# A change to a kernel

A Trainium2 kernel in Tile. Each change is traced through the code before it is run; then its result is given, and at the end why.

## The inputs

From the reference program:

~~~python
D_MODEL = 1024
BATCH = 1
SEQ = 512
DEPTH = 1
DEC_BATCH = 8
DEC_SEQ = 8
PAST_LEN = 4096
PAGE_SIZE = 128
CHUNK = 128
GM_WIDTH = D_MODEL
GM_GROUPS = 8
GM_GROUP_DIM = GM_WIDTH // GM_GROUPS
RET_HEADS = 8
RET_DK = D_MODEL // RET_HEADS
RET_DV = 2 * RET_DK
RET_QK = RET_HEADS * RET_DK
RET_V = RET_HEADS * RET_DV
D_FF = 2816
N_MOD = 9
EPS = 1e-6
ROPE_BASE = 10000.0
IN_SIZES = (GM_WIDTH, GM_WIDTH, RET_QK, RET_QK, RET_V, RET_V, D_MODEL, D_MODEL)
IN_COLS = sum(IN_SIZES)
SPLIT_POINTS = tuple(int(s) for s in np.cumsum(IN_SIZES)[:-1])
kernel_name = "hybrid_gmlp_retention_macaron_adaln_step"
_drawn_inputs = setup_inputs
def setup_inputs(seed: int = 0) -> dict:
    key = jax.random.key(seed)
    ks = jax.random.split(key, 32)
    f32 = jnp.float32
    def nrm(k, shape, scale):
        return jax.random.normal(k, shape, f32) * scale
    def gain(k, shape):
        return 1.0 + 0.02 * jax.random.normal(k, shape, f32)
    return {
        "x_prompt": nrm(ks[0], (BATCH, SEQ, D_MODEL), 1.0),
        "x_sample": nrm(ks[1], (DEC_BATCH, DEC_SEQ, D_MODEL), 1.0),
        "state_ret": nrm(ks[2], (DEPTH, DEC_BATCH, RET_HEADS, RET_DK, RET_DV), 0.5),
        "c_prompt": nrm(ks[3], (BATCH, D_MODEL), 1.0),
        "c_sample": nrm(ks[4], (DEC_BATCH, D_MODEL), 1.0),
        "w_ada": nrm(ks[5], (DEPTH, D_MODEL, N_MOD * D_MODEL), 0.5 * D_MODEL ** -0.5),
        "b_ada": nrm(ks[6], (DEPTH, N_MOD * D_MODEL), 0.01),
        "n1_g": gain(ks[7], (DEPTH, D_MODEL)),
        "w1_gate": nrm(ks[8], (DEPTH, D_MODEL, D_FF), D_MODEL ** -0.5),
        "w1_up": nrm(ks[9], (DEPTH, D_MODEL, D_FF), D_MODEL ** -0.5),
        "w1_down": nrm(ks[10], (DEPTH, D_FF, D_MODEL), D_FF ** -0.5),
        "nm_g": gain(ks[11], (DEPTH, D_MODEL)),
        "w_in": nrm(ks[12], (DEPTH, D_MODEL, IN_COLS), D_MODEL ** -0.5),
        "gm_ln_g": gain(ks[13], (DEPTH, GM_WIDTH)),
        "gm_ln_b": nrm(ks[14], (DEPTH, GM_WIDTH), 0.01),
        "gm_ws": nrm(ks[15], (DEPTH, GM_GROUPS, CHUNK, CHUNK), CHUNK ** -0.5),
        "gm_bs": gain(ks[16], (DEPTH, GM_GROUPS, CHUNK)),
        "w_a": nrm(ks[17], (DEPTH, GM_WIDTH, D_MODEL), GM_WIDTH ** -0.5),
        "w_b": nrm(ks[18], (DEPTH, RET_V, D_MODEL), RET_V ** -0.5),
        "w_o": nrm(ks[19], (DEPTH, D_MODEL, D_MODEL), D_MODEL ** -0.5),
        "n2_g": gain(ks[20], (DEPTH, D_MODEL)),
        "w2_gate": nrm(ks[21], (DEPTH, D_MODEL, D_FF), D_MODEL ** -0.5),
        "w2_up": nrm(ks[22], (DEPTH, D_MODEL, D_FF), D_MODEL ** -0.5),
        "w2_down": nrm(ks[23], (DEPTH, D_FF, D_MODEL), D_FF ** -0.5),
        "final_g": gain(ks[24], (D_MODEL,)),
    }
def setup_inputs(seed=0):
    import zlib
    import numpy as np
    out = dict(_drawn_inputs(seed))
    spreads = {}
    factors = {'n1_g': 8.0,
     'gm_ln_g': 20.668,
     'gm_ln_b': 43.274,
     'gm_bs': 172.276,
     'n2_g': 23.904,
     'final_g': 23.395,
     'w_b': 3.228}
    for name, (base, spread) in spreads.items():
        noise = np.random.default_rng([zlib.crc32(name.encode()), seed]).standard_normal(out[name].shape)
        drawn = base * np.exp(spread * noise) if base else spread * noise
        out[name] = __import__('jax').numpy.asarray(drawn.astype(out[name].dtype))
    for name, factor in factors.items():
        out[name] = (out[name] * factor).astype(out[name].dtype)
    return out
~~~

## The kernel

This version passes the check below. Parts that the changes do not touch are left out, as marked.

~~~python
from contextlib import ExitStack
import concourse.bass as bass
import concourse.tile as tile
from concourse import bass_utils, mybir
from concourse.masks import make_identity
from concourse._compat import with_exitstack
F32 = mybir.dt.float32
F32R = mybir.dt.float32r
AF = mybir.ActivationFunctionType
ALU = mybir.AluOpType
PSUM = bass.MemoryType.PSUM
DRAM = bass.MemoryType.DRAM
P = 128
D = 1024
KC = D // P
# ... lines 16 to 32 left out
GROUPS = (5, 6, 5, 6)
INTO = 28
MID = 45
HALF = (slice(0, H), slice(H, T))
PART = (slice(0, 320), slice(320, T))
PW = (320, T - 320)
BEGIN = """
xt0 xt1 xc0 xt2 xc1 xt3 xc2 xt4 xc3 s5 xt5 xc4 r5 r50 r51 r52 xt6 dg xc5 xt7 xc6 rw xS xc7
rr xr0 xr3 mm0 xr2 M0 tr0 xr1 mm1 m0 nh0 s0 M1 nl0 b00 tr1 b01 m1 wh0 tx0 b10 s1 b11 wl0
N11h0 N11h1 N11l0 N1h0 N11l1 mm2 tx1 N1l0 N1h1 h0a0 T2a1 M2 N1l1 nh1 T2a0 wh1 nl1 tr2 sn0
h1a0 m2 wl1 b20 b21 s2 B21h2 T2b0 B22h2 h0a1 B21l2 T2h0 N3c0 N4c0 N3h0 T2l0 N4h0 N3l0 mm3
B22l2 sn1 N4l0 M3 tr3 h1a1 m3 b30 s3 b31 B21h3 N3c1 p2ah B21l3 T2b1 h0b1 B22h3 p2al p2bh
T2h1 N3h1 N4c1 B22l3 N4h1 p2S h0b0 T2l1 p2U p2bl p2Sh N3l1 h1b0 p2V N4l1 p2Sl e0s0 e0s1 e0m0
e0m1 h1b1 e1a0 p2Uh e1t0 e1s0 p2Ul e1m0 Gh0 P1 e1a1 e1t1 e1s1 Gl0 P2 e1m1 P1s Gh1 Gl1 P5 P6
P5s P6s
"""
INTO_MIX = """
D00 D01 rs00 Wh2 sp00 sq00 ad00 Wl2 D10 rs01 px0 Wh3 sq01 ad01 Wl3 D11 sp01 rs10 sp10 sq10
ad10 Wh6 D20 rs11 Wl6 px1 sq11 sp11 ad11 D21 Wh4 rs20 sq20 Wl4 sp20 ad20 D30 rs21 Wh5 px2
sq21 Wl5 sp21 ad21 D40 rs30 sq30 sp30 ad30 Wh7 Wl7 D50 rs40 sq40 sp40 nh0 ad40 D60 rs50
sq50 nl0 sp50 ad50 wh0 D70 rs60 sq60 sp60 wl0 ad60 D31 rs70 sq70 nh1 sp70 ad70 nl1 D41 rs31
px3 sq31 sp31 rd0 wh1 D51 ad31 rq0 rs41 px4 q00 sq41 wl1 q10 sp41 ad41 q20 D61 rs51 px5 x00 sq51
sp51 ad51 D71 x10 b000 b010 x20 b100 x30 b110 N11h0 rs71 N11h1 rs61 px7 b210 N11l0 px6
sq71 N11l1 sq61 sp61 sp71 b300 ad61 h0a0 b310 b200 ad71 B21h3 B21h2 B21l3 B21l2 rd1 sn0 h0a1
rq1 q01 q11 q21 x01 h0b0 x11 b01 b00 s0 b11 s1 b10 tx0 sn1 tx1 N1h0 x21 h0b1 N1h1 N1l0 N1l1
b20 x31 b21 T2a1 b31 b30 h1a0 s3 e0s1 s2 B22h3 N3c1 B22h2 T2b1 N3h1 B22l2 p2bh T2h1 B22l3
h1a1 p2ah p2bl T2l1 e0s0 e0m0 p2al e0m1 N3l1 h1b0 p2S N4c1 p2U N4h1 T2a0 p2Sh P1 e1t0 T2b0
e1m0 p2Sl T2h0 h1b1 e1a0 T2l0 e1s0 P1s p2V N3c0 p2Uh P2 N4c0 N3h0 p2Ul N4h0 P5 e1a1 N3l0
N4l0 P6 P5s e1s1 N4l1 e1t1 P6s
e1m1
"""
INTO_FFN2 = """
W00 W01 Wh2 rs00 sq00 ad00 Wl2 W10 Wh3 rs01 px0 Wl3 sq01 ad01 W11 Wh4 rs10 sq10 Wl4 ad10 W20
Wh5 rs11 px1 Wl5 sq11 ad11 W21 Wh6 rs20 sq20 Wl6 ad20 W30 Wh7 rs21 px2 sq21 Wl7 ad21 W31
rs30 nh0 sq30 nl0 ad30 W40 rs31 wh0 px3 sq31 wl0 ad31 W50 rs40 nh1 sq40 nl1 ad40 W60 rs50
wh1 sq50 wl1 ad50 W70 rs60 sq60 ad60 W41 rs70 sq70 ad70 rd0 rs41 W51 rq0 px4 q00 sq41 q10
ad41 q20 x10 x00 b100 W61 b110 rs51 b010 x20 px5 N11h1 x30 sq51 b000 N11l1 ad51 b300 N11h0
W71 rs61 b310 N11l0 px6 b200 B21h3 sq61 B21l3 b210 ad61 B21h2 h0a1 rs71 B21l2 px7 sq71 ad71
rd1 sn1 h0a0 rq1 p2bh q01 q11 p2bl q21 x01 h0b1 sn0 x11 b00 s0 b01 b10 s1 b11 tx0 tx1 N1h0
# ... lines 72 to 78 stand in the diff
    nc = tc.nc
    PE, DVE, ACT, POOL = nc.tensor, nc.vector, nc.scalar, nc.gpsimd
    cst = ctx.enter_context(tc.tile_pool(name="cst", bufs=1))
    tp = ctx.enter_context(tc.tile_pool(name="tp", bufs=1))
    pp = ctx.enter_context(tc.tile_pool(name="pp", bufs=8, space=PSUM))
    dr = ctx.enter_context(tc.tile_pool(name="dr", bufs=1, space=DRAM))
    wp = ctx.enter_context(tc.tile_pool(name="wp", bufs=1))
    places = ExitStack()
    def lines(home, shape, **kw):
        n = 1
        for d in shape[1:]:
            n *= d
        t = home.tile([shape[0], -(-n // 16) * 16], F32, **kw)[:, 0:n]
        if len(shape) == 3:
            t = t.rearrange("p (a b) -> p a b", b=shape[2])
        if len(shape) == 4:
            t = t.rearrange("p (a b c) -> p a b c", b=shape[2], c=shape[3])
        return t
    count = [0]
    def nm(s):
        count[0] += 1
        return f"{s}_{count[0]}"
    now = {"wraw": None, "slu": None}
    turn = [0, 0]
    def pool(stack, name, side="left"):
        return stack.enter_context(tc.tile_pool(name=nm(name), bufs=1, side=side, reuse_waits="tile"))
    pool(ctx, "line", "right").tile([P, 24], F32, name="line")
    now["xa"], now["xs1"] = pool(places, "xa"), pool(places, "xs1")
    now["sn"], now["whs"] = pool(places, "sn"), pool(places, "whs")
    def slot(shape, dt=F32):
        turn[1] += 1
        if now["slu"] and turn[1] % (NSLOT + NSLOT2) < NSLOT2:
            return now["slu"].tile(shape, dt, tag="c", name=nm("c"), bufs=NSLOT2)
        return now["sl"].tile(shape, dt, tag="c", name=nm("c"), bufs=now["slots"])
    def nine(home, shape, dt=F32R):
        return now[home].tile(shape, dt, tag="x", name=nm(home), bufs=4 if home == "xa" else 3)
    def nine_w(shape):
        room = 9 * 256 - shape[1] * shape[2] * shape[3]
        return set_in(now["xs1"], shape, room, MID, tag="x", name=nm("xw"), bufs=3)
# ... lines 118 to 120 left out
        return pp.tile([P, 512], F32, tag="ps", name=nm("ps"), bufs=8)
    def set_in(home, shape, room=INTO, at=INTO, **kw):
# ... lines 123 to 125 left out
        t = home.tile([P, n + room], F32R, **kw)[:, at:at + n]
# ... lines 127 to 129 left out
    def raw4(shape):
        turn[0] += 1
        own = now["wraw"] is not None and turn[0] % 4 == 0
        return (now["wraw"] if own else wp).tile(
            [P] + shape, F32, tag="wraw", name=nm("wraw"), bufs=1 if own else 3
        )
    def whl(shape, at=INTO):
        small = len(shape) == 3 and shape[1] == 1
        tag = "whs" if small else "whl"
        return set_in(
            now["whs"] if small else wp, [P] + shape, 64, at + 32 if small else at,
            tag=tag, name=nm(tag), bufs=1 if small else 4,
        )
    def load_raw(src, k0, kc, c0, cols):
        raw = raw4([kc, cols])
        nc.sync.dma_start(
            out=raw, in_=src[k0 * P:(k0 + kc) * P, c0:c0 + cols].rearrange("(k p) c -> p k c", p=P)
        )
        return raw
    def high_low(shape, at=INTO):
        t = whl([2] + shape, at)
        return t[:, 0], t[:, 1]
    def split_w(raw, eng=None, at=INTO):
        hi, lo = high_low(list(raw.shape[1:]), at)
        ACT.copy(out=hi, in_=raw)
        now["lo"] = (eng or DVE).tensor_tensor(out=lo, in0=raw, in1=hi.bitcast(F32), op=ALU.subtract)
        return hi, lo
    def load_w(src, k0, kc, c0, cols, eng=None, at=INTO):
        return split_w(load_raw(src, k0, kc, c0, cols), eng, at)
    def split(hi, lo, src):
        ACT.copy(out=hi, in_=src)
        DVE.tensor_tensor(out=lo, in0=src, in1=hi.bitcast(F32), op=ALU.subtract)
    def run(order, steps):
        traced = nc.cur_bb.bb.instructions
        first = traced[-1]
        for s in order.split():
            steps.pop(s)()
        assert not steps, steps
        at = next(k for k in reversed(range(len(traced))) if traced[k] is first)
# ... lines 169 to 178 left out
    def in_order(insts):
        for p, q in zip(insts, insts[1:]):
            tc.add_manual_dep(
                q.ins, p.ins.name,
                mybir.DependencyInfo(mybir.DependencyClass.NoSync, mybir.DependencyReason.DATA),
                reason="order on one engine",
            )
# ... lines 186 to 209 left out
    xs = [xall[:, c] for c in range(KC)]
    def x2(p):
        return xall[:, 2 * p:2 * p + 2]
    now["hl"] = pool(hreg, "hl", "right")
    now["wraw"] = adas = pool(ffn1, "raw")
# ... lines 215 to 217 left out
    now["ada"], now["M"] = ada_tile, lambda: ada_tile()[:, 0]
# ... lines 219 to 225 left out
    POOL.memset(with_ones, 1.0)
    POOL.tensor_copy(out=onesr, in_=with_ones)
    epsT = lines(cst, [P, 1], name="epsT")
    POOL.memset(epsT, EPS)
# ... lines 230 to 232 left out
    POOL.memset(cs, 0.0)
    xtok = {}
    ss = lines(cst, [P, 2, NT], name="ss")
    POOL.memset(ss, 1.0)
# ... lines 237 to 247 left out
    DVE.tensor_copy(out=cs[:, :, 0:9], in_=psc[:, 0:72].rearrange("p (k c) -> p k c", c=9))
# ... lines 249 to 253 left out
    def ada_copy(ps):
        M = now["M"]()
# ... lines 256 to 268 left out
        DVE.tensor_tensor(out=dst, in0=t if len(dst.shape) == 3 else t.rearrange("p (m j) c -> p m j c", m=2),
                          in1=bias, op=ALU.add)
# ... lines 271 to 274 left out
    def ada_strip(s, pause=0.0):
        ps = bank()
        for kk in range(2):
            ws = [now["ada"]() for _ in range(2)]
# ... lines 279 to 333 left out
    def scaled(idx, f):
        t = lines(cst, [P, KC, 9], tag="gate", name=nm("gate"), bufs=1)
        DVE.tensor_scalar(out=t, in0=mT[:, idx * 8:(idx + 1) * 8, :], scalar1=f, scalar2=None, op0=ALU.mult)
        return t
    def bl(ap):
# ... lines 339 to 341 left out
    class Norm:
        def __init__(self, eng=POOL):
            self.eng, self.all = eng, None
# ... lines 345 to 347 left out
                self.all = tp.tile([P, T], F32, tag="all", name=nm("all"), bufs=1)
# ... lines 349 to 353 left out
        def sum(self, h):
            t = self.t[h].pop(0)
            if self.n[h]:
                (DVE if self.n[h] == KC - 1 else self.eng).tensor_tensor(
# ... lines 358 to 381 left out
    def resid(x, ps, c, h, g):
# ... lines 383 to 387 left out
        if h == 1:
            u = tp.tile([P, NS], F32, tag="s", name=nm("s"), bufs=3)
            DVE.tensor_tensor(out=bl(u), in0=bl(ps[:, w:PW[h]]), in1=bc(g[:, c, 1:9]), op=ALU.mult)
            return lambda: POOL.tensor_tensor(out=x[:, NP:T], in0=x[:, NP:T], in1=u, op=ALU.add)
# ... lines 392 to 396 left out
        ps = bank() if ps is None else ps
# ... lines 398 to 427 left out
    class Operands:
# ... lines 429 to 462 left out
        def lo(self, name, j):
            (hi, lo), src = (t[:, 2 * j:2 * j + 2] for t in op(name)), self.src(name, j)
            if name == "N11":
                DVE.scalar_tensor_tensor(
                    out=lo, in0=src, scalar=-1.0, in1=hi.bitcast(F32), op0=ALU.mult, op1=ALU.subtract
                )
            else:
                DVE.tensor_tensor(out=lo, in0=src, in1=hi.bitcast(F32), op=ALU.subtract)
        def tx(self, j):
# ... lines 472 to 474 left out
            else:
                self.t[j] = now["hl"].tile([P, 2, H], F32, tag="g", name=nm("tx"), bufs=2)
            DVE.tensor_tensor(out=self.t[j], in0=b11, in1=b12, op=ALU.subtract)
        def sums(self, name, j):
            b11, b12, b21, b22 = self.blocks(j)
            out, x, y, o = {
                "T2a": (b11, b11, b12, ALU.subtract), "T2b": (b11, b11, b22, ALU.add),
                "N3c": (b12, b12, b22, ALU.subtract), "N4c": (b21, b21, b11, ALU.subtract),
            }[name]
            DVE.tensor_tensor(out=out, in0=x, in1=y, op=o)
    def operand_steps(O):
        st = {}
        for j in range(2):
            for n in ("T2", "N3", "N4", "N1"):
                st[f"{n}h{j}"] = lambda n=n, j=j: O.hi(n, j)
                st[f"{n}l{j}"] = lambda n=n, j=j: O.lo(n, j)
            for n in ("B21", "B22"):
                st[f"{n}h{j + 2}"] = lambda n=n, j=j: O.hi(n, j)
                st[f"{n}l{j + 2}"] = lambda n=n, j=j: O.lo(n, j)
            st[f"N11h{j}"] = lambda j=j: O.hi("N11", j)
            st[f"N11l{j}"] = lambda j=j: O.lo("N11", j)
# ... lines 496 to 513 left out
    def pair_steps(p, greg):
        st = {}
        def G(i, f):
            if now.get("slf") is not greg:
                greg.close()
                now["sl"], now["slots"], now["slf"] = pool(greg, "slf", "right"), FSLOT, greg
            f(i)
        for i in range(2):
            for n, f in (("nh", "nh"), ("nl", "nl"), ("wh", "wh"), ("wl", "wl"), ("h0a", "h0a"), ("sn", "snaps"),
                         ("h1a", "h1a"), ("h0b", "h0b"), ("h1b", "h1b"), ("e0s", "e0s"), ("e0m", "e0m"),
                         ("e1a", "e1a"), ("e1s", "e1s"), ("e1t", "e1t"), ("e1m", "e1m")):
                st[f"{n}{i}"] = lambda i=i, f=f: getattr(p[i], f)()
            st[f"Gh{i}"] = lambda i=i: G(i, lambda i: p[i].finish_hi())
            st[f"Gl{i}"] = lambda i=i: G(i, lambda i: p[i].finish_lo())
        for n in ("p2ah", "p2al", "p2bh", "p2bl", "p2S", "p2Sh", "p2Sl", "p2U", "p2V", "p2Uh", "p2Ul"):
            st[n] = lambda n=n: getattr(p[2], n[2:])()
        for n, f in (("P1", "p1"), ("P2", "p2"), ("P5", "p5"), ("P6", "p6"), ("P1s", "p1s"), ("P5s", "p5s"), ("P6s", "p6s")):
            st[n] = lambda f=f: getattr(p[2], f)()
        return st
    def prod(ps, w, x, fresh):
        (wh, wl), (xh, xl) = w, x
        for j in range(4):
            for z, (s, m) in enumerate(((wh, xh), (wh, xl), (wl, xh))):
                PE.matmul(
                    ps[:, :H], lhsT=s[:, j * P:(j + 1) * P], rhs=m[:, j, :],
                    start=fresh and j == 0 and z == 0, stop=j == 3 and z == 2, skip_group_check=True,
                )
        tick(cost(4))
    def snap(ps, t=None):
        if t is None:
            t = now["sn"].tile([P, H], F32, tag="sn", name=nm("sn"), bufs=3)
        ACT.copy(out=t, in_=ps[:, :H])
        return t
    class Weights:
        def put_hi(self, names, src, neg=False):
            hl = whl([2, len(names), 512])
            if neg:
                ACT.activation(out=hl[:, 0], in_=src, func=AF.Copy, scale=-1.0)
            else:
                ACT.copy(out=hl[:, 0], in_=src)
            self.hl[names] = hl, src, neg
        def put_lo(self, names):
            hl, src, neg = self.hl[names]
            if neg:
                now["lo"] = DVE.scalar_tensor_tensor(
                    out=hl[:, 1], in0=src, scalar=-1.0, in1=hl[:, 0].bitcast(F32), op0=ALU.mult, op1=ALU.subtract
                )
            else:
# ... lines 562 to 567 stand in the diff
                out=dst, in_=src[z * 4 * P:(z + 1) * 4 * P, c0:c0 + P].rearrange("(k p) c -> p k c", p=P)
            )
# ... lines 570 to 577 stand in the diff
        def __init__(self, cols, n):
            self.cols, self.n, self.g, self.w, self.hl, self.raw = cols, n, None, {}, {}, []
            for z in range(2):
                t = raw4([2, 4, P])
                for i in range(2):
                    self.block_of(t[:, i], i, z)
                self.raw.append(t.rearrange("p m k c -> p m (k c)"))
        def nh(self):
            self.put_hi(("n11", "n21"), self.raw[0], True)
        def nl(self):
            self.put_lo(("n11", "n21"))
        def wh(self):
            self.put_hi(("a12", "a22"), self.raw[1])
        def wl(self):
            self.put_lo(("a12", "a22"))
        def h0a(self):
            self.A = [bank() for _ in range(2)]
            for ps, w in zip(self.A, ("n11", "n21")):
                prod(ps, self.w[w], op("N11"), True)
        def snaps(self):
            self.s = [snap(ps, half() if self.n and i else None) for i, ps in enumerate(self.A)]
        def h1a(self):
            self.D = [bank() for _ in range(2)]
            for ps, w in zip(self.D, ("n11", "n21")):
                prod(ps, self.w[w], op("N1"), True)
        def h0b(self):
            for ps, w in zip(self.A, ("a12", "a22")):
                prod(ps, self.w[w], op("B21"), False)
        def h1b(self):
            for ps, w in zip(self.D, ("a12", "a22")):
                prod(ps, self.w[w], op("B22"), False)
        def e0s(self):
            self.g = self.g or self.gated()
            ACT.activation(out=self.g[:, HALF[0]], in_=self.A[0][:, :H], func=AF.Silu)
        def e0m(self):
            g = self.g[:, HALF[0]]
            DVE.tensor_tensor(out=g, in0=self.A[1][:, :H], in1=g, op=ALU.mult)
        def e1a(self):
            self.g = self.g or self.gated()
            DVE.tensor_tensor(out=self.g[:, HALF[1]], in0=self.D[0][:, :H], in1=self.s[0], op=ALU.add)
        def e1s(self):
            ACT.activation(out=self.g[:, HALF[1]], in_=self.g[:, HALF[1]], func=AF.Silu)
        def e1t(self):
            self.t = half()
            DVE.tensor_tensor(out=self.t, in0=self.D[1][:, :H], in1=self.s[1], op=ALU.add)
        def e1m(self):
            g = self.g[:, HALF[1]]
# ... lines 625 to 631 stand in the diff
            self.p, self.q = (t.rearrange("p m k c -> p m (k c)") for t in (self.p, self.q))
        def ah(self):
            self.put_hi(("a11", "a22"), self.p)
        def al(self):
            self.put_lo(("a11", "a22"))
# ... lines 637 to 643 stand in the diff
        def U(self):
            DVE.tensor_tensor(out=self.p[:, 0], in0=self.p[:, 1], in1=self.p[:, 0], op=ALU.add)
# ... lines 646 to 661 stand in the diff
        def p1s(self):
            self.s1 = snap(self.A)
        def p2(self):
            self.C = bank()
            prod(self.C, self.w["a12"], op("B21"), True)
        def e2(self):
            self.g = self.gated()
            g = self.g[:, HALF[0]]
            DVE.tensor_tensor(out=g, in0=self.C[:, :H], in1=self.s1, op=ALU.subtract)
            ACT.activation(out=g, in_=g, func=AF.Silu)
        def p5(self):
            self.D = bank()
            prod(self.D, self.w["s1"], op("N1"), True)
        def p5s(self):
            self.s5 = snap(self.D)
        def p6(self):
            prod(self.A, self.w["s2"], op("T2"), False)
        def p6s(self):
            self.s2 = snap(self.A)
        def p3(self):
            prod(self.D, self.w["s4"], op("B22"), False)
            g = self.g[:, HALF[1]]
            DVE.tensor_tensor(out=g, in0=self.D[:, :H], in1=self.s2, op=ALU.subtract)
            ACT.activation(out=g, in_=g, func=AF.Silu)
        def p7(self):
            prod(self.A, self.w["s3"], op("N3"), False)
            self.t = half()
            DVE.tensor_tensor(out=self.t, in0=self.A[:, :H], in1=self.s5, op=ALU.subtract)
        def e7(self):
            g = self.g[:, HALF[1]]
            DVE.tensor_tensor(out=g, in0=g, in1=self.t, op=ALU.mult)
        def p4(self):
            prod(self.A, self.w["a22"], op("N4"), False)
            g = self.g[:, HALF[0]]
            DVE.tensor_tensor(out=g, in0=self.A[:, :H], in1=g, op=ALU.mult)
            self.finish_hi()
            self.finish_lo()
    class Plain2(Plain):
        def __init__(self, cols, n, out, post):
            super().__init__(cols, n)
# ... lines 702 to 714 left out
    class Pair2(Pair):
        def __init__(self, cols, out, post):
            super().__init__(cols)
            self.out, self.post = out, post
        def less(self, i, h, ps, t):
            out = self.out(i, h)
            DVE.tensor_tensor(out=out, in0=ps[:, :H], in1=t, op=ALU.subtract)
            self.post(i, h, out)
        def e2(self):
            self.less(0, 0, self.C, self.s1)
        def p3(self):
            prod(self.D, self.w["s4"], op("B22"), False)
            self.less(0, 1, self.D, self.s2)
# ... lines 728 to 733 left out
    held = []
    def behind():
        while held:
            held.pop(0)()
    def stream(p, begun=False):
        if not begun:
            p.splits()
            p.p1()
            p.p1s()
            p.p2()
        behind()
        p.e2()
        if not begun:
            p.p5()
            p.p5s()
            p.p6()
            p.p6s()
        p.p3()
        p.p7()
        held.append(p.p4)
    class Down:
        def __init__(self, wd, f0, n, home):
            self.wd, self.f0, self.n, self.home = wd, f0, n, home
            self.raw, self.w = {}, {}
        def load(self, c):
            if c not in self.raw:
                self.raw[c] = load_raw(self.wd, self.f0, self.n, c * P, P)
        def hi(self, c):
            self.load(c)
            hl = self.home(c, [P, 2, self.n, P])
            ACT.copy(out=hl[:, 0], in_=self.raw[c])
            self.w[c] = hl[:, 0], hl[:, 1]
        def lo(self, c):
            hi, lo = self.w[c]
            DVE.tensor_tensor(out=lo, in0=self.raw[c], in1=hi.bitcast(F32), op=ALU.subtract)
        def __getitem__(self, c):
            if c not in self.w:
                self.hi(c)
                self.lo(c)
            return self.w[c]
    def home_wd(c, shape):
# ... lines 775 to 781 stand in the diff
            if i < FC:
# ... lines 783 to 788 stand in the diff
                p[i].e2()
            if i in ends:
                gi = ends.index(i)
                f0, n = i - GROUPS[gi], GROUPS[gi]
                W = Down(wd, f0, n, home if i == FC else home_wd)
                W[0]
                W[1]
            if i > 2:
                p[i - 1].p4()
                G.append(p[i - 1].G)
            if 2 < i < FC:
                p[i].p5()
                p[i].p5s()
                p[i].p6()
                p[i].p6s()
            if i == FC:
                held = {}
                for c, h in LAST[:3]:
                    held[c, h] = proj(W[c], G, h, kc=n, ks=range(n - 1))
                def product(c, h):
                    if (c, h) in held:
                        return proj(W[c], G, h, kc=n, ks=[n - 1], ps=held[c, h])
                    return proj(W[c], G, h, kc=n)
                last_down(W, product)
            elif i in ends:
                for c, h in PLAIN:
                    resid_all(xs[c], proj(W[c], G, h, kc=n), c, h, gate())
                    tick(cost(n))
                G = []
            if i < FC:
                p[i].p3()
                p[i].p7()
                p[i].e7()
    w1 = a["w1_gate"][0], a["w1_up"][0]
    a1 = lines(cst, [P, KC, 9], tag="gain", name="a1", bufs=2)
    parts = [First(0), First(1)]
    def cols(w, f):
        return (w[0], f * P), (w[1], f * P)
    pairs = {0: Plain(cols(w1, 0), 0)}
    parts.append(First(2))
    pairs[1] = Plain(cols(w1, 1), 1)
    parts.append(First(3))
    pairs[2] = Pair(cols(w1, 2))
    junk = ada_tile()
    for i in range(2):
        for n in range(NT):
            m = P if n < 4 else NS
            ACT.activation(
                out=junk[0:m, i], in_=xtok[n, i], func=AF.Square, accum_out=ss[0:m, i, n:n + 1]
            )
    psS = bank()
    psX = {}
    def turn_x(c):
# ... lines 842 to 851 left out
    rowr = tp.tile([P, T], F32, tag="all", name="rowr", bufs=1)
# ... lines 853 to 880 left out
    steps = {**operand_steps(Late()), **pair_steps(pairs, greg)}
    for c in range(KC):
        steps[f"xt{c}"] = lambda c=c: turn_x(c)
        steps[f"xc{c}"] = lambda c=c: DVE.tensor_copy(out=xs[c][:, 0:NP], in_=psX[c])
    steps["s5"] = lambda: DVE.tensor_tensor(out=s5, in0=ss[:, 0], in1=ss[:, 1], op=ALU.add)
    steps["r5"] = lambda: ACT.activation(out=r5, in_=s5, func=AF.Abs_reciprocal_sqrt, scale=1.0 / D, bias=epsT)
    steps["r50"] = lambda: DVE.scalar_tensor_tensor(
        out=t5, in0=r5, scalar=-0.5 / D, in1=r5, op0=ALU.mult, op1=ALU.mult)
    steps["r51"] = lambda: DVE.scalar_tensor_tensor(
        out=t5, in0=s5, scalar=D * EPS, in1=t5, op0=ALU.add, op1=ALU.mult)
    steps["r52"] = lambda: DVE.scalar_tensor_tensor(out=r5, in0=t5, scalar=1.5, in1=r5, op0=ALU.add, op1=ALU.mult)
    steps["dg"], steps["rw"], steps["rr"] = diagonals, rows, rows_out
    steps["xS"] = lambda: DVE.tensor_copy(
        out=xall[:, :, NP:T], in_=psS[:, 0:KC * NS].rearrange("p (c t) -> p c t", c=KC))
    for p in range(4):
        steps[f"mm{p}"], steps[f"M{p}"], steps[f"tr{p}"], steps[f"m{p}"] = (
            parts[p].mm, parts[p].copy, parts[p].turn, parts[p].add)
        steps[f"xr{p}"] = lambda p=p: O1().x(p, rowr, slice(0, T))
        for c in range(2):
            steps[f"b{p}{c}"] = lambda p=p, c=c: O1().b(2 * p + c, slice(0, NP))
    run(BEGIN, steps)
# ... lines 902 to 919 left out
    def stream_slots():
        if "stream" not in now:
            greg.close()
            hreg.close()
            now["stream"] = now["sl"], now["slots"] = pool(ffn1, "sls"), SSLOT
    class Kept:
# ... lines 926 to 934 left out
        def post(self, i, h, src):
# ... lines 936 to 940 left out
            if not self.left[i]:
                POOL.dma_start(out=self.dst(i), in_=self[i])
# ... lines 943 to 958 left out
    def last_down1(W, product):
        finish(rest)
        gate, g, ps, rest_of = gate1m(), a2(), {}, {}
# ... lines 962 to 965 left out
        steps = {}
        for c in (2, 3, 6, 4, 5, 7):
            W.load(c)
            steps[f"Wh{c}"] = lambda c=c: W.hi(c)
            steps[f"Wl{c}"] = lambda c=c: W.lo(c)
        w = rg(0), rg(1)
        p = {i: Plain2(w[i][0], i, w[i][1].out, w[i][1].post) for i in range(2)}
        pairs[3] = p[2] = pair2(qk(0))
        steps.update(operand_steps(O))
        ends = pair_steps(p, None)
        for n in ("Gh0", "Gl0", "Gh1", "Gl1"):
            ends.pop(n)
        steps.update(ends)
        for c, h in LAST:
            def d(c=c, h=h):
                ps[c, h] = product(c, h)
            def rs(c=c, h=h):
                rest_of[c] = resid(xs[c], ps[c, h], c, h, gate)
            steps[f"D{c}{h}"], steps[f"rs{c}{h}"] = d, rs
            steps[f"sq{c}{h}"] = lambda c=c, h=h: n2.square(xs[c], h)
            steps[f"ad{c}{h}"] = lambda h=h: n2.sum(h)
            steps[f"sp{c}{h}"] = lambda c=c, h=h: nc.scalar.dma_start(out=x1d[:, c, HALF[h]], in_=xs[c][:, HALF[h]])
            if h:
                steps[f"px{c}"] = lambda c=c: rest_of[c]()
        for h in range(2):
            norm_steps(steps, n2, O, h)
            def q2(h=h):
                n2.q(2, h)
                POOL.dma_start(out=rowd[:, HALF[h]], in_=n2.r[h])
            steps[f"q2{h}"] = q2
        run(INTO_MIX, steps)
    gate1m = memo(gate1)
    ffn(xs, *w1, a["w1_down"][0], gate1m, pairs, home1, last_down1)
    stream(pairs[3], True)
# ... lines 1000 to 1003 left out
    def operands_of_values():
        g = a2()
        row = tp.tile([P, T], F32, tag="all", name=nm("row"), bufs=1)
        POOL.dma_start(out=row, in_=rowd)
        come = []
        for c in range(KC + 1):
            if c < KC:
                come.append(slot([P, T]))
                POOL.dma_start(out=come[c], in_=x1d[:, c])
# ... lines 1013 to 1017 left out
            in_order([now["lo"], DVE.tensor_tensor(out=t, in0=t, in1=row, op=ALU.mult)])
# ... lines 1019 to 1022 left out
            for m, op in ((g[:, c, 1:9], ALU.mult), (mT[:, 24 + c, 1:9], ALU.add)):
                DVE.tensor_tensor(out=bl(t[:, NP:T]), in0=bl(t[:, NP:T]), in1=bc(m), op=op)
# ... lines 1025 to 1027 left out
            DVE.tensor_tensor(out=X[c][1], in0=t, in1=X[c][0].bitcast(F32), op=ALU.subtract)
# ... lines 1029 to 1040 left out
    def mix_pools():
# ... lines 1042 to 1044 left out
        now["wraw"] = None
        now["sl"], now["slots"] = pool(tok_pools, "slt"), NSLOT
# ... lines 1047 to 1049 left out
        POOL.memset(qdS, 0.0)
# ... lines 1051 to 1058 left out
        POOL.memset(tks["mv"], 1.0)
        tks["hs"] = hs = rt.tile([P, KC, P], F32R, name="hs")
        for i in range(KC // 2):
            for z in range(2):
                POOL.tensor_copy(
# ... lines 1064 to 1070 left out
    def rotary(x):
        rope, y = tks["rope"], slot([P, T])
        in_order([
            now["lo"], DVE.tensor_tensor(out=y[0:64], in0=x[64:128], in1=rope[64:128, 1], op=ALU.mult)
        ])
        DVE.tensor_tensor(out=y[64:128], in0=x[0:64], in1=rope[0:64, 1], op=ALU.mult)
        DVE.tensor_tensor(out=x, in0=x, in1=rope[:, 0], op=ALU.mult)
        POOL.tensor_tensor(out=x, in0=x, in1=y, op=ALU.add)
# ... lines 1079 to 1106 left out
        ps = bank()
# ... lines 1108 to 1115 left out
        DVE.tensor_tensor(out=rvs, in0=ps[:, :DV], in1=sw[:, :DV], op=ALU.add)
        tick(16 * 0.109)
        return rv, rvs
    def core(hd, q, k, rg, rv, rvs, OB):
# ... lines 1120 to 1122 left out
        ps = bank()
# ... lines 1124 to 1131 left out
        ps = bank()
        PE.matmul(ps[0:NS, 0:NS], lhsT=k[:, NP:T], rhs=q[:, NP:T], start=True, stop=True)
        scs = rt.tile([NS, NS], F32, tag="scs", name=nm("scs"), bufs=2)
        DVE.tensor_tensor(out=scs, in0=ps[0:NS, 0:NS], in1=hc[0:NS, P:P + NS], op=ALU.mult)
        qd = slot([P, T])
        POOL.tensor_tensor(
# ... lines 1138 to 1140 left out
        POOL.tensor_tensor(
# ... lines 1142 to 1145 left out
        ps = bank()
# ... lines 1147 to 1152 left out
        POOL.tensor_copy(
            out=k2[:, :, 0:2], in_=k[:, NP:T].rearrange("p (z t) -> p z t", z=2).unsqueeze(1).broadcast_to([P, 2, 2, 32])
        )
        POOL.tensor_copy(
            out=k2[:, :, 2:4], in_=k[:, NP:T].rearrange("p (g t) -> p g t", g=2).unsqueeze(2).broadcast_to([P, 2, 2, 32])
        )
        ps = bank()
# ... lines 1160 to 1165 left out
        for g in range(2):
            zk, zv = slice(64 + 32 * g, 96 + 32 * g), slice(96 - 32 * g, 128 - 32 * g)
            c = kx[zk, g * P:(g + 1) * P]
            DVE.scalar_tensor_tensor(
                out=c, in0=ps[zk, g * P:(g + 1) * P], scalar=hc[zk, 329:330], in1=c.bitcast(F32),
                op0=ALU.mult, op1=ALU.subtract,
            )
            DVE.tensor_tensor(out=vx[zv, g], in0=rvs[zk], in1=vx[zk, g].bitcast(F32), op=ALU.subtract)
        km = [slot([P, 4, P], F32R) for _ in range(2)]
        for g in range(2):
            POOL.tensor_tensor(
# ... lines 1177 to 1192 left out
        POOL.dma_start(out=a["ret_state_prompt"][0, 0, hd], in_=S[3])
# ... lines 1194 to 1208 left out
        for e in range(2):
# ... lines 1210 to 1213 left out
            in_order(ins)
# ... lines 1215 to 1229 left out
            in_order(ins)
# ... lines 1231 to 1233 left out
        DVE.tensor_tensor(out=sq[0], in0=sq[0], in1=sq[1], op=ALU.add)
# ... lines 1235 to 1239 left out
        ps = [bank() for _ in range(2)]
# ... lines 1241 to 1243 left out
        r = tp.tile([P, T], F32, tag="all", name=nm("r"), bufs=1)
# ... lines 1245 to 1249 left out
        for j in range(4):
# ... lines 1251 to 1255 left out
            s2 = S0[j].rearrange("p b e -> p (b e)")
            DVE.scalar_tensor_tensor(out=s2, in0=s2, scalar=lg[hd] ** LS, in1=p2, op0=ALU.mult, op1=ALU.add)
            POOL.dma_start(
# ... lines 1259 to 1261 left out
        DVE.scalar_tensor_tensor(out=u, in0=r, scalar=-0.5 / DV, in1=r, op0=ALU.mult, op1=ALU.mult)
# ... lines 1263 to 1266 left out
        DVE.scalar_tensor_tensor(out=r, in0=u, scalar=1.5, in1=r, op0=ALU.add, op1=ALU.mult)
        for e in range(2):
            POOL.tensor_tensor(out=o[e], in0=o[e], in1=rg[e], op=ALU.mult)
# ... lines 1270 to 1275 left out
    def out_b(hds, j, wb, cs=None):
# ... lines 1277 to 1279 left out
        for c in cs or range(n):
# ... lines 1281 to 1286 left out
            if hds[0] == 0:
                POOL.dma_start(out=dst, in_=t)
            else:
                POOL.dma_start(out=dst, in_=t, accum_op=ALU.add)
# ... lines 1291 to 1333 left out
    def layer_norm():
        mv, var, rs, t5 = (tks[n] for n in ("mv", "var", "rs", "t5"))
        lo = now["lo"]
        for n in range(NT):
            m = P if n < 4 else NS
            in_order([lo, DVE.bn_aggr(out=mv[0:m, n, :], in_=tks["stats"][0:m, n])])
        DVE.tensor_scalar(out=var, in0=mv[:, :, 1], scalar1=EPS, scalar2=None, op0=ALU.add)
# ... lines 1341 to 1353 left out
        def store():
            m, i, n, t = done.pop()
            POOL.dma_start(out=vd[0:m, i, n], in_=t)
            if n == 4:
                POOL.dma_start(out=vout[:, i * 512:(i + 1) * 512], in_=t)
        for i in range(2):
            lng, lnb = gains[i]
            for n in range(NT):
                m = P if n < 4 else NS
                t = v[n, i]
                DVE.scalar_tensor_tensor(
                    out=t, in0=t, scalar=mv[0:m, n, 0:1], in1=lng[0:m], op0=ALU.subtract, op1=ALU.mult
# ... lines 1366 to 1376 left out
    def gate_u(g, wu):
        t = slot([P, T])
        for h in range(2):
            ps = proj(wu, X, h)
            ACT.activation(out=t[:, PART[h]], in_=ps[:, :PW[h]], func=AF.Gelu_apprx_tanh)
            tick(cost(KC))
        POOL.dma_start(out=ud[:, g], in_=t)
# ... lines 1384 to 1393 left out
        DVE.tensor_tensor(out=mixers[i], in0=mixers[i], in1=mixers[4][:, 0:P].unsqueeze(1).broadcast_to([P, 4, P]), op=ALU.mult)
# ... lines 1395 to 1414 left out
    for hd in range(HEADS):
# ... lines 1416 to 1420 left out
        q, k, *gates = rows.pop(hd)
# ... lines 1422 to 1454 left out
    def mix(g):
        gs = slice(g % 4 * P, (g % 4 + 1) * P)
        w, b, wd8 = mixers[g // 4][:, g % 4], mixers[2 + g // 4][:, g % 4], mixers[6]
        ps = bank()
# ... lines 1459 to 1467 left out
        DVE.tensor_tensor(
            out=bl(t[:, NP:T]), in0=bl(p2[:, 0:NS]),
            in1=b[:, 0:LS].unsqueeze(1).broadcast_to([P, NB, LS]), op=ALU.add,
        )
        (POOL if g % 2 else DVE).tensor_tensor(out=t, in0=t, in1=us[g], op=ALU.mult)
# ... lines 1473 to 1490 left out
    now["slu"] = pool(tok_pools, "slu")
# ... lines 1492 to 1497 left out
    def last_b(j):
        wb = load_w(a["w_b"][0], 2 * HEADS - 2, 2, j * 512, 512, at=MID)
        for c in range(4 * j, 4 * j + 4):
# ... lines 1501 to 1504 left out
            POOL.tensor_tensor(out=acc[c], in0=acc[c], in1=sb[c], op=ALU.mult)
    fetch_gates(range(4))
    now["xa"] = xx
# ... lines 1508 to 1517 left out
    late = []
    def merge(c, h):
        t = sa[c][:, PART[h]]
        DVE.tensor_tensor(out=t, in0=t, in1=acc[c][:, PART[h]], op=ALU.add)
        split(X[c][0][:, PART[h]], X[c][1][:, PART[h]], t)
    for pr in ([0], [1], [2], [3], [4], [5], [6, 7]):
        W = {c: load_w(a["w_a"][0], 0, KC, c * P, P, at=MID) if c else first_a for c in pr}
# ... lines 1525 to 1531 left out
                DVE.tensor_tensor(out=t, in0=ps[:, :PW[h]], in1=t, op=ALU.mult)
                if len(pr) == 2:
                    merge(c, h)
                tick(cost(KC))
        if len(pr) == 1:
            late.append(pr[0])
        if pr[0] in (1, 3):
            last_b(pr[0] // 2)
        if pr[0] == 2:
            fetch_gates(range(4, KC))
        if pr[0] > 1:
            for c in late[:1 if pr[0] < 5 else KC]:
                late.remove(c)
                for h in range(2):
                    merge(c, h)
    def x2(p):
        return xt2[p]
    finish()
    now["slu"] = None
    tok_pools.close()
    ffn2, st = ExitStack(), ExitStack()
    hreg, greg = ExitStack(), ExitStack()
    xp = pool(st, "xp2", "right")
    for p in range(KC // 2):
        xt2.append(xp.tile([P, 2, T], F32, tag="x", name=nm("x2"), bufs=4))
        nc.sync.dma_start(out=xt2[p], in_=x1d[:, 2 * p:2 * p + 2, :])
    xs = [xt2[c // 2][:, c % 2] for c in range(KC)]
    now["xs1"], now["sn"], now["whs"] = pool(ffn2, "xs1"), pool(ffn2, "sn"), pool(ffn2, "whs")
    now["wraw"] = pool(ffn2, "raw")
    ops.clear()
    now["hl"] = pool(hreg, "hl", "right")
    hb_pool = pool(greg, "hb", "right")
    ops["near"] = ("N11", "B21", "B22")
    n3 = Norm()
    O = Operands(gain(7, 2), 6, hb_pool)
    g2 = mT[:, 40:48, :]
    wg, wu = a["w2_gate"][0], a["w2_up"][0]
    warm(AF.Abs_reciprocal_sqrt)
    for c in range(2, KC):
        Wo.load(c)
# ... lines 1572 to 1577 stand in the diff
        steps[f"Wl{c}"] = lambda c=c: Wo.lo(c)
    for c, h in LAST:
        def d(c=c, h=h):
            psO[c, h] = proj(Wo[c], X, h)
        def rs(c=c, h=h):
            rest_of[c] = resid(xs[c], psO[c, h], c, h, g2)
        steps[f"W{c}{h}"], steps[f"rs{c}{h}"] = d, rs
        steps[f"sq{c}{h}"] = lambda c=c, h=h: n3.square(xs[c], h)
        steps[f"ad{c}{h}"] = lambda h=h: n3.sum(h)
        if h:
            steps[f"px{c}"] = lambda c=c: rest_of[c]()
    for h in range(2):
        norm_steps(steps, n3, O, h)
    run(INTO_FFN2, steps)
    n4 = Norm()
    tok = {}
    def tok_part(n, cs):
        m = P if n < 4 else NS
        for c in cs:
            if c % 4 == 0:
                tok[n, c // 4] = bank()
            PE.transpose(
                tok[n, c // 4][0:m, c % 4 * P:(c % 4 + 1) * P], in_=xs[c][:, n * P:n * P + m], identity=ident
            )
    def tok_end(n):
        m = P if n < 4 else NS
        cl = slice(n * P, n * P + m)
        ps = bank()
        PE.matmul(ps[0:m, 0:2], lhsT=n4.all[:, cl], rhs=ones[:, 0:2], start=True, stop=True)
        r = tp.tile([m, 1], F32, tag="rf", name=nm("rf"), bufs=5)
        t = tp.tile([m, 1], F32, tag="tf", name=nm("tf"), bufs=5)
        ACT.activation(out=r, in_=ps[0:m, 0:1], func=AF.Abs_reciprocal_sqrt, scale=1.0 / D, bias=epsT[0:m])
        DVE.scalar_tensor_tensor(out=t, in0=r, scalar=-0.5 / D, in1=r, op0=ALU.mult, op1=ALU.mult)
        DVE.scalar_tensor_tensor(out=t, in0=ps[0:m, 0:1], scalar=D * EPS, in1=t, op0=ALU.add, op1=ALU.mult)
        DVE.scalar_tensor_tensor(out=r, in0=t, scalar=1.5, in1=r, op0=ALU.add, op1=ALU.mult)
        dst = a["y_prompt"][0, cl] if n < 4 else a["y_sample"].rearrange("b l d -> (b l) d")
        out = raw4([2, 512])
        for i in range(2):
            y = out[0:m, i]
            if i == 0:
                ACT.activation(out=y, in_=tok[n, i][0:m], func=AF.Copy, scale=r)
            else:
                DVE.tensor_scalar(out=y, in0=tok[n, i][0:m], scalar1=r, scalar2=None, op0=ALU.mult)
            nc.sync.dma_start(out=dst[:, i * 512:(i + 1) * 512], in_=y)
    def early_tokens():
        for n in range(2):
            tok_part(n, range(KC))
            tok_end(n)
            yield 0.0
    def after2(c, h):
        n4.add(xs[c], h)
        ACT.activation(out=xs[c][:, HALF[h]], in_=xs[c][:, HALF[h]], func=AF.Copy, scale=vec[:, 96 + c:97 + c])
        if c == KC - 1 and h == 0:
            start(early_tokens(), 4.0)
        if h == 1 and c in (5, 6):
            for n in range(2, NT):
                tok_part(n, range(5) if c == 5 else (5,))
    gate2 = memo(lambda: scaled(8, 0.5))
    def last_down2(W, product):
        warm(AF.Abs_reciprocal_sqrt)
        ahead = {(0, 0): 2, (0, 1): 3, (1, 0): 6, (1, 1): 7, (2, 1): 4, (3, 1): 5}
        for c, h in LAST:
            if (c, h) in ahead:
                W[ahead[c, h]]
# ... lines 1642 to 1648 stand in the diff
    for n in range(2, NT):
        tok_end(n)
    greg.close()
    ffn2.close()
    hreg.close()
    st.close()
    xxreg.close()
_OUTS = [
    ("y_prompt", (1, NP, D)),
    ("y_sample", (NB, LS, D)),
    ("ret_state_prompt", (1, 1, HEADS, P, DV)),
    ("ret_state_sample", (1, NB, HEADS, P, DV)),
    ("gmlp_v_sample", (1, NB, LS, D)),
]
_PLAIN = ["x_prompt", "x_sample", "state_ret", "w_ada", "w1_gate", "w1_up", "w1_down",
          "w_in", "gm_ln_g", "gm_ln_b", "gm_bs", "w_a", "w_b", "w_o", "w2_gate", "w2_up", "w2_down"]
def shape_constants():
    import numpy as np
    f32 = np.float32
    inv = (10000.0 ** (-np.arange(64) / 64)).astype(f32)
    pos = np.concatenate([np.arange(NP), np.tile(4096 + np.arange(LS), NB)]).astype(f32)
    ang = (pos[None, :] * inv[:, None]).astype(f32).astype(np.float64)
    rope = np.zeros((P, 2, T), f32)
    rope[0:64, 0], rope[64:128, 0] = np.cos(ang), np.cos(ang)
    rope[0:64, 1], rope[64:128, 1] = np.sin(ang), -np.sin(ang)
    hconst = np.zeros((HEADS, P, 338), f32)
    i = np.arange(P)
    j = np.arange(NS)
    scale = P ** -0.5
    for h in range(HEADS):
        g = 1.0 - 2.0 ** (-5 - h)
        d = i[None, :] - i[:, None]
        hconst[h, :, 0:P] = np.where(d >= 0, g ** np.maximum(d, 0), 0.0) * scale
        d = j[None, :] - j[:, None]
        same = (j[None, :] // LS) == (j[:, None] // LS)
        hconst[h, 0:NS, P:P + NS] = np.where((d >= 0) & same, g ** np.maximum(d, 0), 0.0) * scale
        hconst[h, :, 192:320] = (g ** (i + 1.0))[None, :]
        hconst[h, :, 320:328] = (g ** (np.arange(LS) + 1.0))[None, :]
        hconst[h, :, 328] = g ** (P - 1.0 - i) * scale
# ... lines 1688 to 1723 left out
~~~

## The check

Each version is built for the chip and then run in the instruction-level simulator with its race detector on. The run must end, and the outputs must be finite and agree with the reference within bounds. A version can fail by a data race, a semaphore race, a deadlock, NaN or inf, wrong values, a read of memory that it has not written, or a refusal by the build. The simulator fills memory that was never written with NaN and refuses most reads of bytes that still belong to an earlier tile. Tile gives a tile its slot at its first write; tiles of one tag take their slots in the order in which the code first writes them, while other ready work may be reordered; a deadlock over slots is found when the kernel is built.

## Change 1, to the kernel above

~~~diff
--- before.py
+++ after.py
@@ -72,7 +72,7 @@
 h0b0 x31 N1h1 N1l0 b31 b30 N1l1 T2a0 s3 h1a0 x21 T2a1 e0s0 s2 B22h3 N3c1 b20 e0m0 e0s1 h1a1
 B22l3 p2ah T2b1 N3h1 e0m1 p2al b21 T2h1 B22h2 T2b0 P2 B22l2 T2h0 N3l1 h1b1 p2S N3c0 p2U N3h0
 N4c0 p2Sh h1b0 p2V N4h0 N3l0 e1a1 p2Sl e1s1 T2l1 P1 e1a0 p2Uh e1t0 T2l0 e1s0 P5 p2Ul P1s
-N4c1 P6 P5s N4l0 N4h1 e1t1 N4l1 P6s e1m1 e1m0 Gh1 Gh0 Gl1 Gl0
+N4c1 P6 P5s N4l0 N4h1 e1t1 N4l1 P6s e1m1 e1m0 Gh0 Gh1 Gl0 Gl1
 """
 @with_exitstack
 def layer_kernel(ctx: ExitStack, tc: tile.TileContext, a):
@@ -562,6 +562,7 @@
                 now["lo"] = DVE.tensor_tensor(out=hl[:, 1], in0=src, in1=hl[:, 0].bitcast(F32), op=ALU.subtract)
             for i, m in enumerate(names):
                 self.w[m] = (hl[:, 0, i], hl[:, 1, i])
+            return now["lo"]
         def block_of(self, dst, i, z):
             src, c0 = self.cols[i]
             nc.sync.dma_start(
@@ -570,8 +571,8 @@
         def finish_hi(self):
             self.G = slot([P, T], F32R), slot([P, T], F32R)
             ACT.copy(out=self.G[0], in_=self.g)
-        def finish_lo(self):
-            DVE.tensor_tensor(out=self.G[1], in0=self.g, in1=self.G[0].bitcast(F32), op=ALU.subtract)
+        def finish_lo(self, eng=None):
+            (eng or DVE).tensor_tensor(out=self.G[1], in0=self.g, in1=self.G[0].bitcast(F32), op=ALU.subtract)
         def gated(self):
             return now["hl"].tile([P, T], F32, tag="g", name=nm("g"), bufs=2)
     class Plain(Weights):
@@ -625,7 +626,7 @@
             DVE.tensor_tensor(out=g, in0=g, in1=self.t, op=ALU.mult)
     class Pair(Weights):
         def __init__(self, cols):
-            self.cols, self.w, self.hl = cols, {}, {}
+            self.cols, self.w, self.hl, self.did = cols, {}, {}, {}
             self.p, self.q = (raw4([2, 4, P]) for _ in range(2))
             for t, m, i, z in ((self.p, 0, 0, 0), (self.q, 1, 1, 0), (self.p, 1, 1, 1), (self.q, 0, 0, 1)):
                 self.block_of(t[:, m], i, z)
@@ -637,7 +638,7 @@
         def bh(self):
             self.put_hi(("a12",), self.q[:, 0:1])
         def bl(self):
-            self.put_lo(("a12",))
+            return self.put_lo(("a12",))
         def S(self):
             DVE.tensor_tensor(out=self.p[:, 1], in0=self.q[:, 1], in1=self.p[:, 1], op=ALU.add)
             DVE.tensor_tensor(out=self.q[:, 1], in0=self.q[:, 1], in1=self.p[:, 0], op=ALU.add)
@@ -646,16 +647,16 @@
         def Sh(self):
             self.put_hi(("s2", "s1"), self.p)
         def Sl(self):
-            self.put_lo(("s2", "s1"))
+            return self.put_lo(("s2", "s1"))
         def V(self):
-            DVE.tensor_tensor(out=self.q[:, 0], in0=self.p[:, 0], in1=self.q[:, 0], op=ALU.add)
+            return DVE.tensor_tensor(out=self.q[:, 0], in0=self.p[:, 0], in1=self.q[:, 0], op=ALU.add)
         def Uh(self):
             self.put_hi(("s4", "s3"), self.q)
         def Ul(self):
             self.put_lo(("s4", "s3"))
         def splits(self):
             for f in (self.ah, self.al, self.bh, self.bl, self.S, self.U, self.Sh, self.Sl, self.V, self.Uh, self.Ul):
-                f()
+                self.did[f.__name__] = f()
         def p1(self):
             self.A = bank()
             prod(self.A, self.w["a11"], op("N11"), True)
@@ -775,7 +776,7 @@
         return set_in(now["hl"], shape, 64, MID, tag="wd", name=nm("wd"), bufs=2)
     def home_whl(c, shape):
         return home_wd(c, shape) if c in (0, 1, 4, 5) else whl(shape[1:], MID)
-    def ffn(xs, wg, wu, wd, gate, p, home, last_down):
+    def ffn(xs, wg, wu, wd, gate, p, home, last_down, busy=False):
         ends = [sum(GROUPS[:i + 1]) for i in range(len(GROUPS))]
         G = [p[0].G, p[1].G]
         for i in range(2, FC + 1):
@@ -783,6 +784,10 @@
                 if i > 2:
                     p[i] = Pair(((wg, i * P), (wu, i * P)))
                     p[i].splits()
+                    if busy and i == 3:
+                        in_order([p[3].did["Sl"], p[3].did["V"]])
+                    if busy and i == 4:
+                        in_order([p[3].did["Sl"], p[4].did["bl"]])
                     p[i].p1()
                     p[i].p1s()
                     p[i].p2()
@@ -1572,6 +1577,8 @@
     w2 = wg, wu
     pairs = {0: Plain(cols(w2, 0), 0), 1: Plain(cols(w2, 1), 1), 2: Pair(cols(w2, 2))}
     steps = {**operand_steps(O), **pair_steps(pairs, greg)}
+    for k in range(2):
+        steps[f"Gl{k}"] = lambda k=k: pairs[k].finish_lo(POOL)
     psO, rest_of = {}, {}
     for c in range(2, KC):
         steps[f"Wh{c}"] = lambda c=c: Wo.hi(c)
@@ -1642,7 +1649,7 @@
             resid_all(xs[c], product(c, h), c, h, gate2())
             after2(c, h)
             tick(cost(W.n))
-    ffn(xs, wg, wu, a["w2_down"][0], gate2, pairs, home_whl, last_down2)
+    ffn(xs, wg, wu, a["w2_down"][0], gate2, pairs, home_whl, last_down2, True)
     finish()
     for n in range(2, NT):
         tok_part(n, (6, 7))
~~~

### Trace

1. Hunks in order.
   - `INTO_FFN2` tail: `Gh1 Gh0 Gl1 Gl0` becomes `Gh0 Gh1 Gl0 Gl1`. It touches the first four tiles of tag "c" in pool `slf`.
   - `put_lo` returns `now["lo"]`.
   - `finish_lo` gets an `eng` argument. It touches `G[1]`, `G[0]` and `g`.
   - `Pair.__init__` adds `did`; `bl`, `Sl` and `V` return their instruction; `splits` stores each result by name.
   - `ffn` gets `busy=False`, with two `in_order` calls at i = 3 and i = 4.
   - In the second FFN, `steps["Gl0"]` and `steps["Gl1"]` are replaced by versions on `POOL`.
   - The last `ffn` call passes `True`.
   No shape, bank or pool size changes.

2. Order string. The four removed tokens are the four added ones, so `run` pops the same names and `assert not steps` holds. Does any G step now precede its data? `e1m1 e1m0` still stand before all four. `Gh0` copies `p[0].g`, whose halves come from `e0m0` and `e1m0`, both earlier in the string. `Gh1` needs `e0m1` and `e1m1`, also earlier. `Gh0` precedes `Gl0` and `Gh1` precedes `Gl1`, so `self.G` exists when `finish_lo` runs.

3. Pool opening. The old `Gl` lambda went through `G(i, f)`, which closes `greg` and opens `slf`. The new lambda calls `pairs[k].finish_lo(POOL)` directly. Is the pool open by then? `Gh0` still goes through `G`, is the first G step in the string, and sets `now["slf"] = greg`. `Gh1` then finds it set. `finish_hi` calls `slot` for both `G[0]` and `G[1]`, so `finish_lo` allocates nothing itself. `now["slu"] = None` was set before this phase, so `slot` uses `now["sl"]`, the new pool. Closed.

4. Slots of tag "c" in `slf`. First writes are now G0 high, G1 high, G0 low, G1 low; before, they were G1 high, G0 high, G1 low, G0 low. Either way the first four slots go to the same four tiles, with pairs 0 and 1 exchanged. All four are read by the first group's down products, so they live until the same point, i = 5, where `PLAIN` products read `G`. The value of `FSLOT` is on a line left out, but demand in that tag is unchanged in number.

5. Tag "g" of pool `hl`, two buffers. `e0s0` precedes `e0s1` in the string, so p0's `g` is first and p1's second. The next, `p[2].e2()` at i = 2, needs one of them released. p0's `g` is last read by `Gh0` (ACT) and `Gl0` (now POOL). `p[3].e2()` needs the other, released by `Gh1` and `Gl1`. Can Pool be held by something that waits on `p[2].e2`? `Gl0` waits for `Gh0` and for the space of `G[1]`, which reuses space of the closed `greg`. The readers of that space are instructions of the current steps, which do not consume `G`, and the two G copies and subtractions feed only the later down products. Pool's other work in code order, the norm sums and the `x[:, NP:T]` adds of `px`, comes earlier in the string or later in `ffn`. No wait runs backwards, so no cycle forms here.

6. Legality of the moved instruction: `(eng or DVE).tensor_tensor(out=self.G[1], in0=self.g, in1=self.G[0].bitcast(F32), op=ALU.subtract)`. All three operands are in SBUF: `g` in `hl`, `G` in `slf`. The Trainium skill's PSUM page forbids GpSimd any PSUM operand; none is here. Both inputs are float32 of shape [P, T] and the output is F32R [P, T], 128 partitions each. Is Pool writing F32R acceptable? `POOL.tensor_copy(out=onesr, ...)` and the copies into `hs`, an F32R tile, show Pool writing that type. The arithmetic is an fp32 subtract, which the GPSIMD page places on Pool's ordinary elementwise path, so the low part keeps its value up to rounding.

7. Ordering around the move. Writer of `G[0]` is ACT, writer of `g` is DVE, reader of `G[1]` is PE. These are tile accesses that Tile records, so it emits the cross-engine waits. The GPSIMD page warns that consecutive Pool instructions are no barrier between its cores; does `Gl` read what the preceding Pool instruction wrote? Its inputs come from DVE and ACT, and `Gl1` reads nothing `Gl0` wrote. Each core also handles its own partitions in and out. Sharing SBUF ports with the Vector engine costs time only.

8. Names and returns. `f.__name__` on a bound method gives "Sl", "V", "bl", and the values are what these methods now return. `V` returns its DVE instruction; `bl` and `Sl` return `put_lo`'s `now["lo"]`, set in both branches just before by a DVE call. `in_order` uses `.ins`, as it already does with `now["lo"]` at `rotary`. `Pair2` calls `super().__init__(cols)`, so `did` exists when `stream` runs `p.splits()`. `Plain` has no `did`, but the printed code never calls `splits` on it. `Pair.p4` calls `self.finish_lo()` without an argument, giving DVE.

9. The indices in `ffn`. At i = 2, `i > 2` is false, so nothing new runs. At i = 3, `p[3]` has just been built and split; the edge makes `V` follow `Sl`. At i = 4, `p[3].did` is still there and `p[4]` is split; `bl` of 4 follows `Sl` of 3. From i = 5 on, nothing. In the first FFN `busy` is False, so its own `p[3]`, a `Pair2` begun by steps without `splits`, is never asked for `did`.

10. Can the new edges deadlock? Within `splits` the order is `Sl, V`, and pair 3 is traced before pair 4, so both edges point forward in code. Slots need care, because tag "whl" has four buffers and some first writes wait on later code. Pair 2 uses three whl tiles (a, S, U); a12 goes to "whs" because `shape[1] == 1`. Pair 3 then takes a, S, U. Pair 3's S tile is fourth after pair 2's a tile, whose last reader is `p[2].p4()`, traced after `p[3].p2()`. So `Sh` and `Sl` of 3 wait for `p[2].p4`.

11. Does `p[2].p4` need `V` of 3? Its product uses `w["a22"]` of pair 2, `N4` and bank `A`; its DVE work uses `g` and new G slots. Before it in PE code stand `p[3].p1` and `p[3].p2`, which use a11 and a12 of pair 3, from `al` and `bl`; neither needs `V`. `p[3].e2` needs `C`, `s1` and a `g` buffer, covered in step 5. `V` feeds only `Uh`, whose tile follows S in the tag anyway. So holding `V` back closes no loop.

12. Second edge: `bl` of 4 writes the whs tile, whose one buffer is freed by `p[3].p2`. Holding it until `Sl` of 3 delays `p[4].p2`. `Sl` of 3 depends on `p[2].p4`, and `p[3].p6` needs it before that point in code. Nothing leading to `Sl` of 3 needs pair 4. Pair 4's raw tiles could wait on pair 3's raws, released after `Ul` of 3, but that runs from pair 3 to pair 4, the same direction. No cycle.

13. Are NoSync edges safe here? Both ends of each are DVE instructions, and neither pair shares bytes: `Sl` reads `p` and writes its hl tile, while `V` reads `p[:, 0]` and `q[:, 0]` and writes `q[:, 0]`. No data dependence is replaced by an unsynchronised one.

14. Weighing. No fault was found. The riskiest access is the Pool subtraction into `G[1]`. It is closed by `ACT.copy(out=self.G[0], in_=self.g)` coming first in the string and by all its operands being SBUF tiles that Tile tracks. The next risk is the pair of edges against the whl ring, closed because `p[2].p4` needs neither `V` of 3 nor `bl` of 4. The remaining doubt is the left-out scheduling lines. The forecast is a pass.

Verdict before the run: it passes the check (chance of passing: 89 in 100).

### Result

The version passed the check. It also gave the right result on a Trainium2 chip.

## Why change 1 passed

A near version deadlocked:

~~~text
DeadlockException: Deadlock detected!
Tile g_2102_14847 (needed by I-14848, InstTensorTensor from kernel.py::670) is waiting for a slot of tag 'g' of pool 'hl_1990' (bufs=2); all of that tag's slots are held by g_2078_14647, g_2080_14656.
Tile sn_2117_14962 (needed by I-14963, InstTensorCopy from kernel.py::545) is waiting for a slot of tag 'sn' of pool 'sn_1987' (bufs=3); all of that tag's slots are held by sn_2093_14811, sn_2096_14833, sn_2111_14914.
Tile wraw_2167_15364 (needed by I-15365, InstDMACopy from kernel.py::145) is waiting for a slot of tag 'wraw' of pool 'raw_1989' (bufs=1); all of that tag's slots are held by wraw_2137_15138.
[cut]
~~~

From that version to this one (the hunks that bear on the fault; 7 others are left out):

~~~diff
--- before.py
+++ after.py
@@ -73,5 +73,5 @@
 B22l3 p2ah T2b1 N3h1 e0m1 p2al b21 T2h1 B22h2 T2b0 P2 B22l2 T2h0 N3l1 h1b1 p2S N3c0 p2U N3h0
 N4c0 p2Sh h1b0 p2V N4h0 N3l0 e1a1 p2Sl e1s1 T2l1 P1 e1a0 p2Uh e1t0 T2l0 e1s0 P5 p2Ul P1s
-N4c1 P6 P5s N4l0 N4h1 e1t1 N4l1 P6s e1m1 e1m0 Gh1 Gh0
+N4c1 P6 P5s N4l0 N4h1 e1t1 N4l1 P6s e1m1 e1m0 Gh0 Gh1 Gl0 Gl1
 """
 @with_exitstack
@@ -776,5 +777,5 @@
     def home_whl(c, shape):
         return home_wd(c, shape) if c in (0, 1, 4, 5) else whl(shape[1:], MID)
-    def ffn(xs, wg, wu, wd, gate, p, home, last_down, late=()):
+    def ffn(xs, wg, wu, wd, gate, p, home, last_down, busy=False):
         ends = [sum(GROUPS[:i + 1]) for i in range(len(GROUPS))]
         G = [p[0].G, p[1].G]
@@ -797,7 +802,4 @@
                 p[i - 1].p4()
                 G.append(p[i - 1].G)
-            if i == 4:
-                for k in late:
-                    p[k].finish_lo()
             if 2 < i < FC:
                 p[i].p5()
@@ -1577,5 +1579,5 @@
     steps = {**operand_steps(O), **pair_steps(pairs, greg)}
     for k in range(2):
-        steps.pop(f"Gl{k}")
+        steps[f"Gl{k}"] = lambda k=k: pairs[k].finish_lo(POOL)
     psO, rest_of = {}, {}
     for c in range(2, KC):
@@ -1648,5 +1650,5 @@
             after2(c, h)
             tick(cost(W.n))
-    ffn(xs, wg, wu, a["w2_down"][0], gate2, pairs, home_whl, last_down2, (0, 1))
+    ffn(xs, wg, wu, a["w2_down"][0], gate2, pairs, home_whl, last_down2, True)
     finish()
     for n in range(2, NT):
~~~

The place that could most easily break is tag "g" of pool `hl`, `bufs=2`. `p[2].e2()` calls `self.gated()` at i = 2, and pairs 0 and 1 hold `g` tiles. Each is released only after `finish_lo` has read it. Here `Gh0 Gh1 Gl0 Gl1` end `INTO_FFN2`, so both reads precede `ffn`; the `POOL` override changes the engine and skips the `G` wrapper, which `Gh0` has already run.

The near version popped `Gl{k}` and called `p[k].finish_lo()` under `if i == 4:`, after `p[2].p4()` (i = 3) and `p[3].p4()`. `finish_lo` makes the first write of `self.G[1]`, a tag "c" tile. The check's rule that tiles of one tag are first written in code order puts it behind the G tiles of pairs 2 and 3. Pair 2's G tiles are computed from pair 2's `g`, which waits for a "g" slot that only those late `finish_lo` calls release: a cycle.

The message fits: g_2102_14847, needed by I-14848, an InstTensorTensor, finds both slots held by g_2078_14647 and g_2080_14656. Likely these are `e2` of pair 2 and the tiles of pairs 0 and 1. The sn and wraw waits are likely downstream.

The new `in_order` edges all run forward in code and close no loop.

The trace in hindsight. The forecast was right. Step 5 decided it: both `g` tiles lose their last readers before `p[2].e2()`.
- Step 9, "its own `p[3]`, a `Pair2` begun by steps without `splits`": at i = 3 the first FFN builds `Pair(...)` and calls `splits()`; `last_down1` replaces `pairs[3]` only at i = FC.
- Step 10, "So `Sh` and `Sl` of 3 wait for `p[2].p4`", and step 12, "depends on `p[2].p4`": pair 2's S tile is last read by `P5` and `P6` in the string, so a slot is free earlier.
- Step 11, "`V` feeds only `Uh`": `Ul` also reads `self.q`.
- Step 13, "neither pair shares bytes": `Sl` and `V` of pair 3 both read `p[:, 0]`. Neither writes it, so no data dependence is lost and the conclusion stands.

Step 5's readers of the closed `greg` space and step 6's `hs` copies rest on left-out lines. The pass settles the doubt about scheduling.

To carry over. When a tile's last read is moved and that read also makes the first write of another tag's tile, check that neither tag's next slot waits on the other through the code order of first writes.
